# A change to a kernel

A Trainium2 kernel in Tile for eight cores. Each change is traced through the code before it is run; then its result is given, and at the end why.

## The inputs

From the reference program:

~~~python
D_MODEL = 1024
BATCH = 1
SEQ = 256
DEPTH = 2
N_MEM = 256
BLOCK_Q = 128
EPS = 1e-6
ROPE_THETA = 10000.0
DA_HEADS = 4
DA_DIM = 64
DA_QK = DA_HEADS * 2 * DA_DIM
DA_V = DA_HEADS * 2 * DA_DIM
SB_HEADS = 4
SB_DIM = 128
SB_W = SB_HEADS * SB_DIM
GD_HEADS = 4
GD_DIM = 128
GD_W = GD_HEADS * GD_DIM
GD_CONV = 4
GD_CHUNK = 64
N_BRANCH = 3
IN_SPLITS = (DA_QK, DA_QK, DA_V, SB_W, SB_W, SB_W, GD_W, GD_W, GD_W, GD_W, GD_HEADS, GD_HEADS, N_BRANCH * D_MODEL)
D_IN = 2 * DA_QK + DA_V + 3 * SB_W + 4 * GD_W + 2 * GD_HEADS + N_BRANCH * D_MODEL
X_HEADS = 4
X_DIM = 128
X_W = X_HEADS * X_DIM
D_FF_DENSE = 2816
N_EXPERTS = 8
TOP_K = 2
D_FF_EXPERT = 3584
N_DENSE_LAYERS = (DEPTH + 1) // 2
N_MOE_LAYERS = DEPTH // 2
kernel_name = 'hybrid_diff_stickbreak_deltanet_moe'
~~~

The reference program's inputs, by name, type and shape, before any split over the cores:

~~~text
x: bfloat16 [1, 256, 1024]
mem: bfloat16 [1, 256, 1024]
norm_mix: bfloat16 [2, 1024]
w_in: bfloat16 [2, 1024, 8200]
gd_conv: bfloat16 [2, 4, 1536]
lam_q1: bfloat16 [2, 64]
lam_k1: bfloat16 [2, 64]
lam_q2: bfloat16 [2, 64]
lam_k2: bfloat16 [2, 64]
da_subln: bfloat16 [2, 128]
gd_a_log: bfloat16 [2, 4]
gd_dt_bias: bfloat16 [2, 4]
gd_norm: bfloat16 [2, 128]
w_br_a: bfloat16 [2, 512, 1024]
w_br_b: bfloat16 [2, 512, 1024]
w_br_c: bfloat16 [2, 512, 1024]
w_out: bfloat16 [2, 1024, 1024]
norm_x: bfloat16 [2, 1024]
norm_mem: bfloat16 [2, 1024]
w_q_x: bfloat16 [2, 1024, 512]
w_kv_x: bfloat16 [2, 1024, 1024]
w_o_x: bfloat16 [2, 512, 1024]
norm_ffn: bfloat16 [2, 1024]
w_gate_dense: bfloat16 [1, 1024, 2816]
w_up_dense: bfloat16 [1, 1024, 2816]
w_down_dense: bfloat16 [1, 2816, 1024]
w_router: bfloat16 [1, 1024, 8]
w_gate_exp: bfloat16 [1, 8, 1024, 3584]
w_up_exp: bfloat16 [1, 8, 1024, 3584]
w_down_exp: bfloat16 [1, 8, 3584, 1024]
norm_final: bfloat16 [1024]
~~~

## The kernel

This version passes the check below. Parts that the changes do not touch are left out, as marked.

~~~python
import math
import numpy as np
import ml_dtypes
import concourse.bass as bass
import concourse.tile as tile
from concourse import mybir
BF = mybir.dt.bfloat16
F16 = mybir.dt.float16
F32 = mybir.dt.float32
I32 = mybir.dt.int32
A = mybir.AluOpType
AF = mybir.ActivationFunctionType
AX = mybir.AxisListType
ALL = ("core_a", "core_b", "hbm")
GRP = [list(range(8))]
EPS = 1e-6
NEG = -1.0e30
RS128 = 128.0 ** -0.5
def input_shard_spec():
    return {
        "w_br_a": (None, None, ALL),
        "w_br_b": (None, None, ALL),
# ... lines 23 to 36 left out
def _tables():
# ... lines 38 to 46 left out
        same = (i[:, None] // (2 * s)) == (i[None, :] // (2 * s))
# ... lines 48 to 63 left out
    C = np.zeros((128, 256), np.float32)
    S = np.zeros((128, 256), np.float32)
    for p in range(128):
        C[p] = c[:, p % 32]
# ... lines 68 to 70 left out
    t["iota"] = np.tile(np.arange(256, dtype=np.float32)[None], (128, 1))
    t["eye8"] = np.eye(8, dtype=np.float32)
    return t
def kernel(tc, ins, outs):
# ... lines 75 to 82 left out
    def table(name, dt):
        key = (name, dt)
        if key not in tb:
            arr = tabs[name]
            if dt == BF:
                arr = arr.astype(ml_dtypes.bfloat16)
            elif dt == F16:
                arr = arr.astype(np.float16)
            tb[key] = nc.inline_tensor(np.ascontiguousarray(arr), name=f"tab_{name}_{dt.name if hasattr(dt, 'name') else dt}".replace(".", "_"))
        return tb[key]
    from contextlib import ExitStack
    es = ExitStack()
    with es:
        reg = es.enter_context(tc.sbuf_pool(name="reg", bufs=1))
        pp = es.enter_context(tc.psum_pool(name="ps", bufs=4))
        flip = [0]
        def PS(shape, dt=F32, tag=None):
            if tag is None:
                flip[0] ^= 1
                tag = "go"[flip[0]]
            return pp.tile(shape, dt, tag="ps" + tag, name="ps" + tag)
        def PG(shape, dt=F32):
            return PS(shape, dt, "g")
        def PO(shape, dt=F32):
            return PS(shape, dt, "o")
        KB = 1024
        SLOT = 24 * KB
        BYTES = {BF: 2, F16: 2, F32: 4, I32: 4}
        def R(shape, dt, name, off):
            return reg.tile(shape, dt, name=name, offset=off)
        class Area:
            def __init__(self, base, limit):
                self.base, self.cur, self.limit, self.memo = base, base, limit, {}
            def __call__(self, shape, dt, name, tag=None):
                tag = tag or name
# ... lines 118 to 120 left out
                n = (n + 31) // 32 * 32
                if tag not in self.memo:
                    self.memo[tag] = (self.cur, n)
                    self.cur += n
                    assert self.cur <= self.limit, (name, self.cur, self.limit)
                off, size = self.memo[tag]
                assert n <= size, (name, n, size)
                return R(shape, dt, name, off)
        LOW = 7 * SLOT
        TOP = LOW + 39 * KB + 768
        CT = Area(LOW, LOW + 11 * KB)
        MA = Area(LOW + 11 * KB, TOP)
        MIX = Area(5 * SLOT, 7 * SLOT)
        FFA = Area(5 * SLOT, 7 * SLOT)
        agC = MA([128, 8, 296], BF, "agC0", "agC")
        MB = Area(LOW + 11 * KB + 4736, TOP)
        AG = {"agA", "agB", "agC", "agD"}
        class _W:
            cur = MIX
        area = _W()
        def W(shape, dt, name, tag=None):
            if tag in AG and area.cur is not MB or tag == "agC":
                return MA(shape, dt, name, tag)
            return area.cur(shape, dt, name, tag)
        mm = nc.tensor.matmul
        act = nc.scalar.activation
        V = nc.vector
        G = nc.gpsimd
        nc.scalar.preload_act_table_set("natural_log_exp_and_others")
        def after(ins, prev):
            tc.add_manual_dep(ins.ins, prev.ins.name, mybir.DependencyInfo(mybir.DependencyClass.Sync, mybir.DependencyReason.DATA), reason="pace")
        pace = []
        def bulk(out, in_, depth=3):
            d = nc.sync.dma_start(out=out, in_=in_)
            if len(pace) >= depth:
                after(d, pace[-depth])
            pace.append(d)
# ... lines 158 to 160 left out
        U = CT([128, 128], F32, "U")
        lneg = MA([128, 128], F32, "lneg")
        lvl = MA([128, 7, 128], F16, "lvl")
        msb = MA([128, 2, 128], BF, "msb")
        mda = MA([128, 256], BF, "mda")
        rope = MA([128, 512], F32, "rope")
        iota = CT([128, 256], F32, "iota")
        onesb = CT([128, 128], BF, "onesb")
        onesf = CT([128, 256], F32, "onesf")
        onehot = CT([128, 8], F32, "onehot")
        epsc = CT([128, 1], F32, "epsc")
        onec = CT([128, 1], F32, "onec")
        cb = MA([128, 4, 128], BF, "cb")
        rows = R([8, 128], BF, "rows", 4 * SLOT + 12 * KB + 0)
        rowb = R([25, 128], BF, "rowb", 4 * SLOT + 12 * KB + 256)
        rowc = R([24, 128], BF, "rowc", 4 * SLOT + 12 * KB + 512)
        gt = CT([128, 33], F32, "gt")
        gtc = CT([128, 24], F32, "gtc")
        lamv = MIX([128, 4, 2, 64], BF, "lamv")
        lamp = MIX([128, 2, 2, 64], F32, "lamp")
        lams = MIX([128, 2, 2], F32, "lams")
        neglam = MA([128, 2], F32, "neglam")
        subg = MA([128, 2], F32, "subg")
        alog = MA([128, 2, 2], BF, "alog")
        nexpA = MA([128, 2], F32, "nexpA")
        sgn = MA([128, 2, 2], F32, "sgn")
        dtv = MA([128, 2, 2, 2], F32, "dtv")
        gfin = CT([128, 1024], BF, "gfin")
        wr = CT([128, 8], BF, "wr")
        wrf = CT([128, 8], F32, "wrf")
        diag = MA([128, 12, 128], F16, "diag")
        xin = R([128, 2, 1024], BF, "xin", 3 * SLOT)
        memin = R([128, 2, 1024], BF, "memin", 3 * SLOT + 4 * KB)
        memg = [R([128, 8, 256], F16, "memg%d" % l, 3 * SLOT + 8 * KB + l * 4 * KB) for l in range(2)]
        xg0 = R([128, 8, 256], F16, "xg0", 3 * SLOT + 16 * KB)
        xown = R([128, 2, 128], BF, "xown", 3 * SLOT + 20 * KB)
        S = nc.sync
        S.dma_start(out=rows[0:8, :], in_=ins["norm_mix"][0].rearrange("(a p) -> a p", p=128))
        for b in range(2):
            S.dma_start(out=xin[:, b, :], in_=ins["x"][0, b * 128:(b + 1) * 128, :])
        S.dma_start(out=cb[:], in_=table("cb", BF)[:, :].rearrange("p (a q) -> p a q", a=4))
        for s3 in (1, 0, 2):
            S.dma_start(out=rowc[s3 * 4:s3 * 4 + 4, :], in_=ins["gd_conv"][0, :, bass.ds(s3 * 512 + g * 128, 128)])
        for l in range(2):
            G.dma_start(out=alog[:, 0, l:l + 1], in_=ins["gd_a_log"][l:l + 1, bass.ds(g, 1)].to_broadcast([128, 1]))
            G.dma_start(out=alog[:, 1, l:l + 1], in_=ins["gd_dt_bias"][l:l + 1, bass.ds(g, 1)].to_broadcast([128, 1]))
        G.dma_start(out=rowb[0:16, :], in_=ins["norm_mem"][:, :].rearrange("l (a p) -> (l a) p", p=128))
        G.dma_start(out=rowb[16:18, :], in_=ins["da_subln"][:, :])
        G.dma_start(out=rowb[18:20, :], in_=ins["gd_norm"][:, :])
        G.dma_start(out=rowb[20:21, :], in_=ins["norm_mix"][1:2, bass.ds(pid * 128, 128)])
        G.dma_start(out=rowb[21:23, :], in_=ins["norm_x"][:, :])
        G.dma_start(out=rowb[23:25, :], in_=ins["norm_ffn"][:, :])
# ... lines 213 to 220 left out
        def load_layer_win(l, base):
            d = {}
            DM = (lambda out, in_: bulk(out, in_, 2)) if l else (lambda out, in_: nc.sync.dma_start(out=out, in_=in_))
            wgd = R([128, 4, 8, 128], BF, f"wgd{l}", base)
            wab = R([128, 8, 8], BF, f"wab{l}", base + 8 * KB)
            wv = R([128, 8, 2, 128], BF, f"wv{l}", base + 8 * KB + 128)
            wsb = R([128, 2, 8, 128], BF, f"wsb{l}", base + 12 * KB + 128)
            wda = R([128, 2, 8, 128], BF, f"wda{l}", base + 16 * KB + 128)
            wga = R([128, 3, 8, 128], BF, f"wga{l}", base + 20 * KB + 128)
            wdsw = R([128, 2, 8, 128], BF, f"wdsw{l}", base + 26 * KB + 128)
            def ld(dst, off):
                DM(out=dst, in_=win[l, :, bass.ds(off, 128)].rearrange("(k p) n -> p k n", p=128))
            for i, o in enumerate((3584, 3072)):
                ld(wgd[:, i], o + g * 128)
            if l == 0:
                nc.sync.dma_start(out=lvl[:], in_=table("lvl", F16)[:, :, :])
            DM(out=wab[:], in_=win[l, :, 5120:5128].rearrange("(k p) n -> p k n", p=128))
            ld(wgd[:, 2], 4096 + g * 128)
            ld(wsb[:, 0], 1536 + g * 128)
            ld(wsb[:, 1], 2048 + g * 128)
            if l == 0:
                nc.sync.dma_start(out=msb[:], in_=table("msb", BF)[hs, :].rearrange("p (b q) -> p b q", b=2))
            ld(wv[:, :, 0, :], 2560 + g * 128)
            ld(wv[:, :, 1, :], 1024 + g * 128)
            if l == 0:
                nc.sync.dma_start(out=rope[:], in_=table("rope", F32)[:, :])
                nc.sync.dma_start(out=mda[:], in_=table("mda", BF)[hs, :])
                for i, nme in enumerate(("lam_q1", "lam_k1", "lam_q2", "lam_k2")):
                    nc.sync.dma_start(out=lamv[:, i], in_=ins[nme][:, :].rearrange("l d -> (l d)").unsqueeze(0).to_broadcast([128, 128]).rearrange("p (l d) -> p l d", l=2))
            ld(wda[:, 0], 0 + g * 128)
            ld(wda[:, 1], 512 + g * 128)
            ld(wgd[:, 3], 4608 + g * 128)
            d.update(wgd=wgd, wab=wab, wv=wv, wsb=wsb, wda=wda, wga=wga, wdsw=wdsw, ldg=lambda: [ld(wga[:, i], 5128 + i * 1024 + pid * 128) for i in range(3)])
            return d
        def load_layer_small(l, base):
            d = {}
            DM = (lambda out, in_: bulk(out, in_, 2)) if l else (lambda out, in_: nc.sync.dma_start(out=out, in_=in_))
            wbr = R([128, 3, 4, 128], BF, f"wbr{l}", base)
            wo = R([128, 8, 128], BF, f"wo{l}", base + 3 * KB)
            wq = R([128, 8, 128], BF, f"wq{l}", base + 5 * KB)
            wox = R([128, 4, 128], BF, f"wox{l}", base + 7 * KB)
            for i, nme in enumerate(("w_br_a", "w_br_b", "w_br_c")):
                DM(out=wbr[:, i], in_=ins[nme][l].rearrange("(k p) n -> p k n", p=128))
            DM(out=wo[:], in_=ins["w_out"][l].rearrange("(k p) n -> p k n", p=128))
            DM(out=wq[:], in_=ins["w_q_x"][l].rearrange("(k p) n -> p k n", p=128))
            DM(out=wox[:], in_=ins["w_o_x"][l].rearrange("(k p) n -> p k n", p=128))
            d.update(wbr=wbr, wo=wo, wq=wq, wox=wox)
            return d
        def load_wkv(l):
            wkv = R([128, 2, 8, 128], BF, f"wkv{l}", 4 * SLOT + 4 * KB + l * 4 * KB)
            for i in range(2):
                nc.sync.dma_start(out=wkv[:, i], in_=ins["w_kv_x"][l, :, bass.ds(i * 512 + g * 128, 128)].rearrange("(k p) n -> p k n", p=128))
            return wkv
        lw[0] = load_layer_win(0, 0)
        V.memset(onesb[:], 1.0)
# ... lines 276 to 281 left out
        lw[0]["ldg"]()
        lw[0].update(load_layer_small(0, 32 * KB))
        S.dma_start(out=xown[:], in_=ins["x"][0, :, bass.ds(pid * 128, 128)].rearrange("(b p) d -> p b d", p=128))
        nc.sync.dma_start(out=memin[:], in_=ins["mem"][0].rearrange("(b p) d -> p b d", p=128))
        wkvs = [load_wkv(0), load_wkv(1)]
        FC = [(0, 128), (128, 128), (256, 96)]
        wfg = R([128, 8, 352], BF, "wfg", 2 * SLOT)
        wfu = R([128, 8, 352], BF, "wfu", 2 * SLOT + 5632)
        wfd = R([128, 3, 1024], BF, "wfd", 2 * SLOT + 11264)
        nc.sync.dma_start(out=wfg[:], in_=ins["w_gate_dense"][0].rearrange("(k p) n -> p k n", p=128))
        nc.sync.dma_start(out=wfu[:], in_=ins["w_up_dense"][0].rearrange("(k p) n -> p k n", p=128))
        for i, (o, n) in enumerate(FC):
            nc.sync.dma_start(out=wfd[0:n, i, :], in_=ins["w_down_dense"][0, o:o + n, :])
        S.dma_start(out=onehot[:], in_=table("eye8", F32)[bass.ds(pid, 1), :].to_broadcast([128, 8]))
        S.dma_start(out=iota[:], in_=table("iota", F32)[:, :])
        S.dma_start(out=gfin[:], in_=ins["norm_final"][:].unsqueeze(0).to_broadcast([128, 1024]))
        S.dma_start(out=wr[:], in_=ins["w_router"][0])
        for l in (1,):
            for s3 in range(3):
                S.dma_start(out=rowc[l * 12 + s3 * 4:l * 12 + s3 * 4 + 4, :], in_=ins["gd_conv"][l, :, bass.ds(s3 * 512 + g * 128, 128)])
        def moe_load(i):
            sl = [4, 3, 2, 0, 1, 5, 6][i]
            a = R([128, 8, 512], BF, f"mg{i}", sl * SLOT)
            b = R([128, 8, 512], BF, f"mu{i}", sl * SLOT + 8 * KB)
            c = R([128, 4, 1024], BF, f"md{i}", sl * SLOT + 16 * KB)
            for q in range(4):
                bulk(a[:, q * 2:q * 2 + 2], ins["w_gate_exp"][0, 0, q * 256:(q + 1) * 256, i * 512:(i + 1) * 512].rearrange("(k p) n -> p k n", p=128))
            for q in range(4):
                bulk(b[:, q * 2:q * 2 + 2], ins["w_up_exp"][0, 0, q * 256:(q + 1) * 256, i * 512:(i + 1) * 512].rearrange("(k p) n -> p k n", p=128))
            for q in range(4):
                bulk(c[:, q], ins["w_down_exp"][0, 0, i * 512 + q * 128:i * 512 + (q + 1) * 128, :])
            mg_.append(a), mu_.append(b), md_.append(c)
        mg_, mu_, md_ = [], [], []
        psg = PG([128, 8], BF)
        nc.tensor.transpose(psg[:], rows[:], identb[0:8, 0:8])
        V.tensor_copy(gt[:, 0:8], psg[:])
        def gains_conv(l):
            ps = PO([128, 24], BF)
            if l == 0:
                nc.tensor.transpose(ps[:, 0:12], rowc[0:12, :], identb[0:12, 0:12])
            else:
                nc.tensor.transpose(ps[:, 0:24], rowc[0:24, :], identb[0:24, 0:24])
            V.tensor_copy(gtc[:, l * 12:l * 12 + 12], ps[:, l * 12:l * 12 + 12])
        def gains_b():
            ps = PO([128, 25], BF)
            nc.tensor.transpose(ps[:], rowb[:], identb[0:25, 0:25])
            V.tensor_copy(gt[:, 8:33], ps[:])
        def gcol(i):
            return gt[:, i:i + 1]
        def rsqrt_act(dst, src, scale):
            act(dst, src, AF.Ln, bias=epsc[:], scale=scale)
            act(dst, dst, AF.Exp, scale=-0.5)
        def sigmoid_act(dst, yc, n=128):
            act(dst, yc, AF.Exp, scale=-1.0)
            act(dst, dst, AF.Ln, bias=onec[0:n])
            act(dst, dst, AF.Exp, scale=-1.0)
        def bcast_rstd(rtok, dst):
            ps = PS([128, 2, 128])
            for b in range(2):
                dg = W([128, 128], F32, "dg", "dg%d" % b)
                V.tensor_scalar(dg[:], identf[:], rtok[:, b:b + 1], None, op0=A.mult)
                mm(ps[:, b, :], onesf[:, 0:128], dg[:], start=True, stop=True)
            V.tensor_copy(dst[:], ps[:].rearrange("p b q -> p (b q)"))
        cnt = [0]
        def exchange(dst, src, pat, kind):
            with tc.collective(replica_groups=GRP, shared_outs=[dst], sems=1) as cc:
                (rs,) = cc.sems
                inc = cc.remote_dma_broadcast_einops(dst, src, remote_sem=rs, **{kind: pat})
                cc.wait_inc(rs, inc, acquire=[dst])
        def dt_prep():
            act(nexpA[:], alog[:, 0, :], AF.Exp)
            V.tensor_scalar(nexpA[:], nexpA[:], -1.0, None, op0=A.mult)
            for l in range(2):
                V.tensor_copy(dtv[:, l, :, 0], alog[:, 1, l:l + 1].to_broadcast([128, 2]))
        def lam_prep():
            G.tensor_tensor(lamp[:], lamv[:, 0:4:2].rearrange("p a l d -> p l a d"), lamv[:, 1:4:2].rearrange("p a l d -> p l a d"), op=A.mult)
            V.tensor_reduce(lams[:], lamp[:], axis=AX.X, op=A.add)
            act(lams[:], lams[:], AF.Exp)
            V.tensor_tensor(neglam[:], lams[:, :, 1], lams[:, :, 0], op=A.subtract)
            LI = [0.8 - 0.6 * math.exp(-0.3 * l) for l in range(2)]
            for l in range(2):
                V.tensor_scalar(neglam[:, l:l + 1], neglam[:, l:l + 1], -LI[l], None, op0=A.add)
                V.tensor_scalar(subg[:, l:l + 1], gcol(24 + l), 1.0 - LI[l], None, op0=A.mult)
        mssq = W([128, 2], F32, "mssq")
        mjunk = R([128, 1024], BF, "mjunk", 4 * SLOT)
        mrt = MA([128, 2], F32, "mrt")
        mrb = W([128, 256], F32, "mrb")
        kT = MA([128, 2, 256], F16, "kT")
        vM = MA([128, 2, 2, 128], F16, "vM")
        def mem_prep():
            for b in range(2):
                act(mjunk[:], memin[:, b, :], AF.Square, accum_out=mssq[:, b:b + 1])
            rsqrt_act(mrt[:], mssq[:], 1.0 / 1024)
            bcast_rstd(mrt, mrb)
            for k in range(8):
                ps = PO([128, 2, 128], BF)
                for b in range(2):
                    nc.tensor.transpose(ps[:, b, :], memin[:, b, k * 128:(k + 1) * 128], identb[:])
                V.tensor_scalar(memg[0][:, k, :], ps[:].rearrange("p b q -> p (b q)"), gcol(8 + k), None, op0=A.mult)
                act(memg[1][:, k, :], ps[:].rearrange("p b q -> p (b q)"), AF.Copy, scale=gcol(16 + k))
        def mem_kv(l):
            w = wkvs[l]
            ps = PS([128, 256])
            for k in range(8):
                mm(ps[:], w[:, 0, k, :], memg[l][:, k, :], start=(k == 0), stop=(k == 7))
            V.tensor_tensor(kT[:, l, :], ps[:], mrb[:], op=A.mult)
            for b in range(2):
                ps = PS([128, 128])
                for k in range(8):
                    mm(ps[:], memg[l][:, k, b * 128:(b + 1) * 128], w[:, 1, k, :], start=(k == 0), stop=(k == 7))
                act(vM[:, l, b, :], ps[:], AF.Copy, scale=mrt[:, b:b + 1])
# ... lines 393 to 395 left out
        xssq = W([128, 2], F32, "xssq")
        xjunk = R([128, 1024], BF, "xjunk", 4 * SLOT + 2 * KB)
        for b in range(2):
            act(xjunk[:], xin[:, b, :], AF.Square, accum_out=xssq[:, b:b + 1])
        for k in range(8):
            ps = PS([128, 2, 128], BF)
            for b in range(2):
                nc.tensor.transpose(ps[:, b, :], xin[:, b, k * 128:(k + 1) * 128], identb[:])
            if k in (2, 5):
                act(xg0[:, k, :], ps[:].rearrange("p b q -> p (b q)"), AF.Copy, scale=gcol(k))
            else:
                V.tensor_scalar(xg0[:, k, :], ps[:].rearrange("p b q -> p (b q)"), gcol(k), None, op0=A.mult)
        rsqrt_act(rt[:], xssq[:], 1.0 / 1024)
        bcast_rstd(rt, rb)
        gains_conv(0)
        def own_x():
            ps = PO([128, 2, 128], BF)
            for b in range(2):
                nc.tensor.transpose(ps[:, b, :], xown[:, b, :], identb[:])
            V.tensor_copy(xs[:], ps[:].rearrange("p b q -> p (b q)"))
        pre = MA([128, 3, 260], F16, "pre")
        V.memset(pre[:, :, 0:4], 0.0)
        qz = MA([128, 2, 128], F16, "qz")
        V.memset(qz[:], 0.0)
        def mixer(l, xall, fill=None, mid=None):
            w = lw[l]
            wgd, wab, wv, wsb, wda, wga, wdsw = (w[n] for n in ("wgd", "wab", "wv", "wsb", "wda", "wga", "wdsw"))
            def xgk(k):
                return xall[:, k, :]
            for s3 in (1, 0, 2):
                for j in range(4):
                    (V if j % 2 and l == 0 else G).tensor_scalar(diag[:, s3 * 4 + j, :], identh[:], gtc[:, l * 12 + s3 * 4 + j:l * 12 + s3 * 4 + j + 1], None, op0=A.mult)
            def proj(wt, pool=PO, own=False):
                ps = pool([128, 128 if own else 256])
                for k in range(8):
                    mm(ps[:], wt[:, k, :], xgk(k)[:, hs] if own else xgk(k), start=(k == 0), stop=(k == 7))
                return ps
            yc = [W([128, 256], F32, "yc%d" % i) for i in range(3)]
            sg = [W([128, 256], F32, "sc%d" % i) for i in range(3)]
            def conv(i):
                ps = proj(wgd[:, i], PG)
                V.tensor_tensor(pre[:, i, 4:260], ps[:], rb[:], op=A.mult)
                s3 = (1, 0, 2)[i]
                pc = PG([128, 256])
                for j in range(4):
                    mm(pc[:], diag[:, s3 * 4 + j, :], pre[:, i, 1 + j:257 + j], start=(j == 0), stop=(j == 3))
                V.tensor_scalar(yc[i][:], pc[:], -44.0, None, op0=A.max)
            def l2n(i):
                y = yc[i]
                V.tensor_tensor(y[:], y[:], sg[i][:], op=A.mult)
                sq = W([128, 256], BF, "sq%d" % i)
                V.tensor_tensor(sq[:], y[:], y[:], op=A.mult)
                psn = PG([128, 256])
                mm(psn[:], onesb[:], sq[:], start=True, stop=True)
                rsqrt_act(sg[i][:], psn[:], 1.0)
            conv(0)
            ab2 = W([128, 8, 2], BF, "ab2")
            V.tensor_copy(ab2[:], wab[:, :, bass.ds(g, 2, 4)])
            psab = PG([128, 2, 2])
            for b in range(2):
                for k in range(8):
                    mm(psab[:, b, :], xgk(k)[:, b * 128:(b + 1) * 128], ab2[:, k, :], start=(k == 0), stop=(k == 7))
            sigmoid_act(sg[0][:], yc[0][:])
            yab = W([128, 2, 2], F32, "yab")
            sab = W([128, 2, 2], F32, "sab")
# ... lines 461 to 465 left out
            act(sab[:], sab[:], AF.Ln, bias=onec[:])
            V.scalar_tensor_tensor(sab[:], yab[:], 0.0, sab[:], op0=A.max, op1=A.add)
            gc = W([128, 2], F32, "gc")
            V.tensor_scalar(gc[:], sab[:, :, 0], nexpA[:, l:l + 1], None, op0=A.mult)
# ... lines 470 to 473 left out
            l2n(0)
            psj = PG([128, 2])
            mm(psj[:, 0:1], U[:], gc[:, 0:1], start=True, stop=True)
            mm(psj[:, 1:2], onesf[:, 0:128], gc[:, 0:1], start=True, stop=False)
            mm(psj[:, 1:2], U[:], gc[:, 1:2], start=False, stop=True)
            bj = W([128, 2], F32, "bj")
            V.scalar_tensor_tensor(bj[:], sab[:, :, 1], -1.0, psj[:], op0=A.mult, op1=A.subtract)
            psE = PG([128, 3, 128])
            mm(psE[:, 0, :], gbc[:, 0, :], U[:], start=True, stop=False)
            mm(psE[:, 0, :], identb[:], mtri, start=False, stop=True)
# ... lines 484 to 488 left out
            E = W([128, 3, 128], F32, "E")
            act(E[:, 0:2, :], psE[:, 0:2, :], AF.Exp, bias=bj[:, 0:1])
            act(E[:, 2, :], psE[:, 2, :], AF.Exp, bias=bj[:, 1:2])
            kn = W([128, 256], F16, "kn")
            V.tensor_tensor(kn[:], yc[0][:], sg[0][:], op=A.mult)
            psG = PG([128, 3, 128])
            mm(psG[:, 0:2, :], kn[:, 0:128], kn[:], start=True, stop=True)
            mm(psG[:, 2, :], kn[:, 128:256], kn[:, 128:256], start=True, stop=True)
            NT = W([128, 3, 128], F16, "NT")
            V.scalar_tensor_tensor(NT[:], psG[:], -1.0, E[:], op0=A.mult, op1=A.mult)
            NTd = NT[:, 0:3:2, :]
            TT = W([128, 2, 128], F16, "TTa")
# ... lines 501 to 503 left out
            for k in range(6):
                (V if k == 0 else G).tensor_tensor(NTm[:, k], NTd, lvl[:, k + 1:k + 2, :].to_broadcast([128, 2, 128]), op=A.mult)
            sigmoid_act(sg[1][:], yc[1][:])
            l2n(1)
            qn = W([128, 256], F16, "qn")
            V.scalar_tensor_tensor(qn[:], yc[1][:], RS128, sg[1][:], op0=A.mult, op1=A.mult)
            conv(2)
            sigmoid_act(sg[2][:], yc[2][:])
            vT = W([128, 256], F16, "vT")
            V.tensor_tensor(vT[:], yc[2][:], sg[2][:], op=A.mult)
            pst = PG([128, 2, 128], F16)
            for b in range(2):
                nc.tensor.transpose(pst[:, b, :], TT[:, b, :], identh[:])
            T = W([128, 2, 128], F16, "Ta")
            V.tensor_copy(T[:], pst[:])
            def ev(dst, ps):
                V.tensor_copy(dst[:, 0, :], ps[:, 0, :])
                act(dst[:, 1, :], ps[:, 1, :], AF.Copy)
            for k in range(6):
                psX = PG([128, 2, 128])
                for b in range(2):
                    mm(psX[:, b, :], NTm[:, k, b, :], T[:, b, :], start=True, stop=True)
                X = W([128, 2, 128], F16, "X", "X%d" % (k % 2))
# ... lines 527 to 537 left out
                if k < 5:
                    T = W([128, 2, 128], F16, "T", "T%s" % ("b" if k % 2 == 0 else "a"))
                    ev(T, psT)
                TT = W([128, 2, 128], F16, "TT", "TT%s" % ("b" if k % 2 == 0 else "a"))
# ... lines 542 to 550 left out
            AT = W([128, 3, 128], F16, "AT")
# ... lines 552 to 706 left out
        def send_x(gi, dt, tag):
            snd = CT([128, 132], F32, "snd" + tag, "snd")
            act(snd[:, 0:128].bitcast(dt), xs[:], AF.Copy, scale=gcol(gi))
            V.tensor_tensor(sqx[:], xs[:], xs[:], op=A.mult)
            ps = PS([128, 2])
            for b in range(2):
                mm(ps[:, b:b + 1], sqx[:, b * 128:(b + 1) * 128], onesb[:, 0:1], start=True, stop=True)
            V.memset(snd[:, 130:132], 0.0)
            V.tensor_copy(snd[:, 128:130], ps[:])
            rcv = W([128, 8, 132], F32, "rcv" + tag, "agC")
            exchange(rcv[:], snd[:], "R p f -> S p R f", "repeat")
            ss = W([128, 2], F32, "ss")
            V.tensor_reduce(ss[:], rcv[:, :, 128:130].rearrange("p r b -> p b r"), axis=AX.X, op=A.add)
            rsqrt_act(rt[:], ss[:], 1.0 / 1024)
            return rcv[:, :, 0:128].bitcast(dt)
        def xattn(l, rcv, dt):
            w = lw[l]
            psq = PS([128, 128])
            for k in range(8):
                mm(psq[:], w["wq"][:, k, :], rcv[:, k, hs], start=(k == 0), stop=(k == 7))
            qx = W([128, 128], dt, "qx%d" % l, "qx")
            V.tensor_copy(qx[:], psq[:])
            psS = PS([128, 256])
            mm(psS[:], qx[:], kT[:, l, :], start=True, stop=True)
            scl = W([128, 1], F32, "scl")
            V.tensor_scalar(scl[:], rt[:, bass.ds(half, 1)], RS128, None, op0=A.mult)
            mx = W([128, 1], F32, "mxx")
            V.tensor_reduce(mx[:], psS[:], axis=AX.X, op=A.max)
            V.scalar_tensor_tensor(mx[:], mx[:], -1.0, scl[:], op0=A.mult, op1=A.mult)
            pe = W([128, 256], F32, "pex")
            sm = W([128, 1], F32, "smx")
            act(pe[:], psS[:], AF.Exp, bias=mx[:], scale=scl[:], accum_out=sm[:])
            V.reciprocal(sm[:], sm[:])
            pn = W([128, 256], F16, "pn")
            V.tensor_scalar(pn[:], pe[:], sm[:], None, op0=A.mult)
            pst = PS([128, 2, 128], F16)
            for b in range(2):
                nc.tensor.transpose(pst[:, b, :], pn[:, b * 128:(b + 1) * 128], identh[:])
            pT = W([128, 2, 128], F16, "pT")
            V.tensor_copy(pT[:], pst[:])
            pso = PS([128, 128])
            for b in range(2):
                mm(pso[:], vM[:, l, b, :], pT[:, b, :], start=(b == 0), stop=(b == 1))
            ox = W([128, 128], F16, "ox")
            V.tensor_copy(ox[:], pso[:])
            oxg = W([128, 8, 128], F16, "oxg", "agA")
            exchange(oxg[:], ox[:], "R p f -> S p R f", "repeat")
            psx = PS([128, 2, 128])
            for h in range(4):
                mm(psx[:], w["wox"][:, h, :], oxg[:, 2 * h:2 * h + 2, :], start=(h == 0), stop=(h == 3))
            V.tensor_tensor(xs[:], xs[:], psx[:].rearrange("p b q -> p (b q)"), op=A.add)
        def ffn0(rcv):
            bcast_rstd(rt, rb)
            hid = W([128, 3, 256], BF, "hid")
            for i, (o, n) in enumerate(FC):
                pg = PS([128, 256])
                pu = PS([128, 256])
                for k in range(8):
                    mm(pg[0:n, :], wfg[:, k, o:o + n], rcv[:, k, :], start=(k == 0), stop=(k == 7))
                for k in range(8):
                    mm(pu[0:n, :], wfu[:, k, o:o + n], rcv[:, k, :], start=(k == 0), stop=(k == 7))
                gN = W([128, 256], F32, "gN", "gN%d" % (i % 2))
                uN = W([128, 256], F32, "uN", "uN%d" % (i % 2))
                V.tensor_tensor(gN[0:n, :], pg[0:n, :], rb[0:n, :], op=A.mult)
                V.tensor_scalar(gN[0:n, :], gN[0:n, :], -44.0, None, op0=A.max)
                gS = W([128, 256], F32, "gS", "gS%d" % (i % 2))
                sigmoid_act(gS[0:n, :], gN[0:n, :], n)
                V.tensor_tensor(gN[0:n, :], gN[0:n, :], gS[0:n, :], op=A.mult)
                V.tensor_tensor(uN[0:n, :], pu[0:n, :], rb[0:n, :], op=A.mult)
                V.tensor_tensor(hid[0:n, i, :], gN[0:n, :], uN[0:n, :], op=A.mult)
            part = W([128, 8, 256], BF, "part", "agB")
            for d in range(0, 8, 2):
                ps = PS([128, 2, 256])
                for dd in range(2):
                    for i, (o, n) in enumerate(FC):
                        mm(ps[:, dd, :], wfd[0:n, i, (d + dd) * 128:(d + dd + 1) * 128], hid[0:n, i, :], start=(i == 0), stop=(i == 2))
                if d % 4 == 0:
                    V.tensor_copy(part[:, d:d + 2, :], ps[:])
                else:
                    act(part[:, d:d + 2, :], ps[:], AF.Copy)
            rp = W([128, 8, 256], BF, "rp", "agA")
            exchange(rp[:], part[:], "R p S f -> S p R f", "rearrange")
            ps = PS([128, 256])
            for r in range(8):
                mm(ps[:], identb[:], rp[:, r, :], start=(r == 0), stop=(r == 7))
            V.tensor_tensor(xs[:], xs[:], ps[:], op=A.add)
        def fill0():
            own_x()
            mem_prep()
            mem_kv(0)
            mem_kv(1)
        def mid0():
            gains_b()
            lam_prep()
        dt_prep()
        mixer(0, xg0[:], fill0, mid0)
        gains_conv(1)
        V.tensor_copy(wrf[:], wr[:])
        lw[1] = load_layer_win(1, 0)
        lw[1]["ldg"]()
        lw[1].update(load_layer_small(1, 32 * KB))
        rcv = send_x(29, F16, "x0")
        xattn(0, rcv, F16)
        rcv = send_x(31, F16, "f0")
        moe_load(0)
        moe_load(1)
        area.cur = FFA
        ffn0(rcv)
        moe_load(2)
        rcv = send_x(28, BF, "m1")
        bcast_rstd(rt, rb)
        area.cur = MIX
        mixer(1, rcv)
        rcv2 = send_x(30, BF, "x1")
        xattn(1, rcv2, BF)
        area.cur = MB
        for i in range(3, 7):
            moe_load(i)
        x2g = W([128, 256], F32, "x2g")
        V.tensor_scalar(x2g[:], xs[:], gcol(32), None, op0=A.mult)
        x2h = W([128, 256], BF, "x2h")
        G.tensor_copy(x2h[:], x2g[:])
        V.tensor_tensor(sqx[:], xs[:], xs[:], op=A.mult)
        snd = CT([128, 148], F32, "sndm", "snd2")
        V.memset(snd[:, 146:148], 0.0)
        psr = PS([128, 2, 9])
        for b in range(2):
            mm(psr[:, b, 0:8], x2g[:, b * 128:(b + 1) * 128], wrf[:], start=True, stop=True)
            mm(psr[:, b, 8:9], sqx[:, b * 128:(b + 1) * 128], onesb[:, 0:1], start=True, stop=True)
        V.tensor_copy(snd[:, 128:146], psr[:].rearrange("p b e -> p (b e)"))
        pst = PS([128, 2, 128], BF)
        for b in range(2):
            nc.tensor.transpose(pst[:, b, :], x2h[:, b * 128:(b + 1) * 128], identb[:])
        act(snd[:, 0:128].bitcast(BF), pst[:].rearrange("p b q -> p (b q)"), AF.Copy)
        rcm = W([128, 8, 148], F32, "rcm", "agC")
        exchange(rcm[:], snd[:], "R p f -> S p R f", "repeat")
        psxt = PS([128, 2, 128])
        for b in range(2):
            nc.tensor.transpose(psxt[:, b, :], xs[:, b * 128:(b + 1) * 128], identf[:])
# ... lines 846 to 853 left out
        for b in range(2):
            V.max(m8[:, b, :], lgs[:, b, :])
        le = W([128, 2, 8], F32, "le")
        V.tensor_tensor(le[:], lgs[:], onehot[:].unsqueeze(1).to_broadcast([128, 2, 8]), op=A.mult)
        l1 = W([128, 2], F32, "l1")
        V.tensor_reduce(l1[:], le[:], axis=AX.X, op=A.add)
        cw = W([128, 6, 2], F32, "cw")
        V.tensor_tensor(cw[:, 0, :], m8[:, :, 1], m8[:, :, 0], op=A.subtract)
        act(cw[:, 0, :], cw[:, 0, :], AF.Exp)
        V.tensor_scalar(cw[:, 1, :], cw[:, 0, :], 1.0, None, op0=A.add)
        V.reciprocal(cw[:, 1, :], cw[:, 1, :])
        V.tensor_tensor(cw[:, 0, :], cw[:, 0, :], cw[:, 1, :], op=A.mult)
        V.tensor_tensor(cw[:, 1, :], cw[:, 1, :], cw[:, 0, :], op=A.subtract)
        V.tensor_tensor(cw[:, 2, :], l1[:], m8[:, :, 0], op=A.is_ge)
        V.tensor_tensor(cw[:, 3, :], l1[:], m8[:, :, 1], op=A.is_ge)
        V.tensor_tensor(cw[:, 1, :], cw[:, 1, :], cw[:, 2, :], op=A.mult)
        V.tensor_tensor(cw[:, 1, :], cw[:, 1, :], cw[:, 0, :], op=A.add)
        V.tensor_tensor(cw[:, 1, :], cw[:, 1, :], cw[:, 3, :], op=A.mult)
        V.tensor_tensor(cw[:, 4, :], rt[:], cw[:, 3, :], op=A.mult)
        psp = PS([128, 4])
        sel = cw[:, 3, :]
        mm(psp[:, 0:1], U[:], sel[:, 0:1], start=True, stop=True)
        mm(psp[:, 1:2], onesf[:, 0:128], sel[:, 0:1], start=True, stop=False)
        mm(psp[:, 1:2], U[:], sel[:, 1:2], start=False, stop=True)
        mm(psp[:, 2:3], onesf[:, 0:128], sel[:, 0:1], start=True, stop=False)
        mm(psp[:, 2:3], onesf[:, 0:128], sel[:, 1:2], start=False, stop=True)
        pos = W([128, 2], F32, "pos")
        V.tensor_scalar(pos[:], psp[:, 0:2], -1.0, None, op0=A.add)
        cnti = W([128, 1], I32, "cnti")
        V.tensor_copy(cnti[:], psp[:, 2:3])
        mpart = W([128, 8, 2, 128], BF, "mpart")
        def moe_block(blk):
            P = W([128, 2, 128], F16, "P")
            Pw = W([128, 2, 128], F16, "Pw")
            for b in range(2):
                V.tensor_scalar(P[:, b, :], iota[:, blk * 128:(blk + 1) * 128], pos[:, b:b + 1], cw[:, 4, b:b + 1], op0=A.is_equal, op1=A.mult)
                V.tensor_scalar(Pw[:, b, :], iota[:, blk * 128:(blk + 1) * 128], pos[:, b:b + 1], cw[:, 1, b:b + 1], op0=A.is_equal, op1=A.mult)
            hg = W([128, 8, 128], BF, "hg")
            for kk in range(2):
                ps = PS([128, 4, 128])
                for k4 in range(4):
                    k = kk * 4 + k4
                    for b in range(2):
                        mm(ps[:, k4, :], rcm[:, k, 0:128].bitcast(BF)[:, b * 128:(b + 1) * 128], P[:, b, :], start=(b == 0), stop=(b == 1))
                (V.tensor_copy if kk == 0 else G_copy)(hg[:, kk * 4:kk * 4 + 4, :], ps[:])
            pst = PS([128, 2, 128], F16)
            for b in range(2):
                nc.tensor.transpose(pst[:, b, :], Pw[:, b, :], identh[:])
            PwT = W([128, 2, 128], F16, "PwT")
            V.tensor_copy(PwT[:], pst[:])
            hidm = W([128, 28, 128], BF, "hidm")
            for i in range(7):
                pg = PO([128, 4, 128])
                pu = PO([128, 4, 128])
                for f in range(4):
                    for k in range(8):
                        mm(pg[:, f, :], mg_[i][:, k, f * 128:(f + 1) * 128], hg[:, k, :], start=(k == 0), stop=(k == 7))
                for f in range(4):
                    for k in range(8):
                        mm(pu[:, f, :], mu_[i][:, k, f * 128:(f + 1) * 128], hg[:, k, :], start=(k == 0), stop=(k == 7))
                sg = W([128, 512], F32, "sg", "sg%d" % (i % 2))
                yg = W([128, 512], F32, "yg", "yg")
                V.tensor_scalar(yg[:], pg[:].rearrange("p f t -> p (f t)"), -44.0, None, op0=A.max)
                sigmoid_act(sg[:], yg[:])
                G.tensor_tensor(sg[:], sg[:], yg[:], op=A.mult)
                V.tensor_tensor(hidm[:, i * 4:i * 4 + 4, :].rearrange("p f t -> p (f t)"), sg[:], pu[:].rearrange("p f t -> p (f t)"), op=A.mult)
            psy = [PG([128, 512]), PG([128, 512])]
            for i in range(7):
                for f in range(4):
                    for n in range(2):
                        mm(psy[n][:], hidm[:, i * 4 + f, :], md_[i][:, f, n * 512:(n + 1) * 512], start=(i == 0 and f == 0), stop=(i == 6 and f == 3))
            y = W([128, 1024], BF, "y", "hg")
            V.tensor_copy(y[:, 0:512], psy[0][:])
            act(y[:, 512:1024], psy[1][:], AF.Copy)
            for b in range(2):
                for n in range(2):
                    ps = PS([128, 4, 128])
                    mm(ps[:].rearrange("p f t -> p (f t)"), PwT[:, b, :], y[:, n * 512:(n + 1) * 512], start=True, stop=True)
                    dst = mpart[:, n * 4:n * 4 + 4, b, :]
                    if blk == 0:
                        (V.tensor_copy if n == 0 else G_copy)(dst, ps[:])
                    else:
                        V.tensor_tensor(dst, dst, ps[:], op=A.add)
        def G_copy(o, i):
            act(o, i, AF.Copy)
        moe_block(0)
        cv = nc.values_load(cnti[0:1, 0:1], min_val=0, max_val=256)
        with tc.If(cv > 128):
            moe_block(1)
        nc.scalar.preload_act_table_set("natural_log_exp_and_others")
        rpm = R([128, 8, 2, 128], BF, "rpm", 0)
        exchange(rpm[:].rearrange("p r b f -> p r (b f)"), mpart[:].rearrange("p r b f -> p r (b f)"), "R p S f -> S p R f", "rearrange")
        ps = PS([128, 256])
        for r in range(8):
            mm(ps[:], identb[:], rpm[:, r].rearrange("p b f -> p (b f)"), start=(r == 0), stop=(r == 7))
        V.tensor_tensor(xtok[:].rearrange("p b f -> p (b f)"), xtok[:].rearrange("p b f -> p (b f)"), ps[:], op=A.add)
        fs = CT([128, 132], F32, "fs", "snd")
        V.memset(fs[:, 130:132], 0.0)
        G.tensor_copy(fs[:, 0:128].bitcast(BF), xtok[:].rearrange("p b f -> p (b f)"))
        fj = W([128, 2, 128], F32, "fj")
        fss = W([128, 2], F32, "fss")
        for b in range(2):
            act(fj[:, b, :], xtok[:, b, :], AF.Square, accum_out=fss[:, b:b + 1])
        V.tensor_copy(fs[:, 128:130], fss[:])
        fr = R([128, 8, 132], F32, "fr", 8 * KB)
        exchange(fr[:], fs[:], "R p f -> S p R f", "repeat")
        V.tensor_reduce(fss[:], fr[:, :, 128:130].rearrange("p r b -> p b r"), axis=AX.X, op=A.add)
        rsqrt_act(rt[:], fss[:], 1.0 / 1024)
        fo = R([128, 2, 1024], BF, "fo", 16 * KB)
        for b in range(2):
            V.scalar_tensor_tensor(fo[:, b, :].rearrange("p (r f) -> p r f", r=8), fr[:, :, b * 64:(b + 1) * 64].bitcast(BF), rt[:, b:b + 1], gfin[:].rearrange("p (r f) -> p r f", r=8), op0=A.mult, op1=A.mult)
            nc.sync.dma_start(out=out[0, b * 128:(b + 1) * 128, :], in_=fo[:, b, :])
~~~

## The check

Each version is built for the chip and then run in the instruction-level simulator with its race detector on. The run must end, and the outputs must be finite and agree with the reference within bounds. A version can fail by a data race, a semaphore race, a deadlock, NaN or inf, wrong values, a read of memory that it has not written, or a refusal by the build. The simulator fills memory that was never written with NaN and refuses most reads of bytes that still belong to an earlier tile. Tile gives a tile its slot at its first write; tiles of one tag take their slots in the order in which the code first writes them, while other ready work may be reordered; a deadlock over slots is found when the kernel is built.

## Change 1, to the kernel above

~~~diff
--- before.py
+++ after.py
@@ -188,7 +188,9 @@
         gfin = CT([128, 1024], BF, "gfin")
         wr = CT([128, 8], BF, "wr")
         wrf = CT([128, 8], F32, "wrf")
-        diag = MA([128, 12, 128], F16, "diag")
+        MA.memo["diag"] = (MA.cur, 3 * KB)
+        XA = Area(MA.cur, MA.cur + 3 * KB)
+        MA.cur += 3 * KB
         xin = R([128, 2, 1024], BF, "xin", 3 * SLOT)
         memin = R([128, 2, 1024], BF, "memin", 3 * SLOT + 4 * KB)
         memg = [R([128, 8, 256], F16, "memg%d" % l, 3 * SLOT + 8 * KB + l * 4 * KB) for l in range(2)]
@@ -300,7 +302,7 @@
             for s3 in range(3):
                 S.dma_start(out=rowc[l * 12 + s3 * 4:l * 12 + s3 * 4 + 4, :], in_=ins["gd_conv"][l, :, bass.ds(s3 * 512 + g * 128, 128)])
         def moe_load(i):
-            sl = [4, 3, 2, 0, 1, 5, 6][i]
+            sl = [4, 3, 2, 0, 5, 6, 1][i]
             a = R([128, 8, 512], BF, f"mg{i}", sl * SLOT)
             b = R([128, 8, 512], BF, f"mu{i}", sl * SLOT + 8 * KB)
             c = R([128, 4, 1024], BF, f"md{i}", sl * SLOT + 16 * KB)
@@ -422,6 +424,7 @@
             wgd, wab, wv, wsb, wda, wga, wdsw = (w[n] for n in ("wgd", "wab", "wv", "wsb", "wda", "wga", "wdsw"))
             def xgk(k):
                 return xall[:, k, :]
+            diag = MA([128, 12, 128], F16, "diag%d" % l, "diag")
             for s3 in (1, 0, 2):
                 for j in range(4):
                     (V if j % 2 and l == 0 else G).tensor_scalar(diag[:, s3 * 4 + j, :], identh[:], gtc[:, l * 12 + s3 * 4 + j:l * 12 + s3 * 4 + j + 1], None, op0=A.mult)
@@ -805,6 +808,7 @@
         lw[1] = load_layer_win(1, 0)
         lw[1]["ldg"]()
         lw[1].update(load_layer_small(1, 32 * KB))
+        area.cur = XA
         rcv = send_x(29, F16, "x0")
         xattn(0, rcv, F16)
         rcv = send_x(31, F16, "f0")
@@ -813,15 +817,19 @@
         area.cur = FFA
         ffn0(rcv)
         moe_load(2)
+        area.cur = XA
         rcv = send_x(28, BF, "m1")
+        area.cur = MIX
         bcast_rstd(rt, rb)
-        area.cur = MIX
         mixer(1, rcv)
+        moe_load(3)
+        area.cur = XA
         rcv2 = send_x(30, BF, "x1")
+        moe_load(4)
+        moe_load(5)
         xattn(1, rcv2, BF)
         area.cur = MB
-        for i in range(3, 7):
-            moe_load(i)
+        moe_load(6)
         x2g = W([128, 256], F32, "x2g")
         V.tensor_scalar(x2g[:], xs[:], gcol(32), None, op0=A.mult)
         x2h = W([128, 256], BF, "x2h")
@@ -882,64 +890,71 @@
         cnti = W([128, 1], I32, "cnti")
         V.tensor_copy(cnti[:], psp[:, 2:3])
         mpart = W([128, 8, 2, 128], BF, "mpart")
-        def moe_block(blk):
+        hg = W([128, 8, 128], BF, "hg")
+        PwT = W([128, 2, 128], F16, "PwT")
+        def moe_gather(blk):
             P = W([128, 2, 128], F16, "P")
             Pw = W([128, 2, 128], F16, "Pw")
             for b in range(2):
                 V.tensor_scalar(P[:, b, :], iota[:, blk * 128:(blk + 1) * 128], pos[:, b:b + 1], cw[:, 4, b:b + 1], op0=A.is_equal, op1=A.mult)
-                V.tensor_scalar(Pw[:, b, :], iota[:, blk * 128:(blk + 1) * 128], pos[:, b:b + 1], cw[:, 1, b:b + 1], op0=A.is_equal, op1=A.mult)
-            hg = W([128, 8, 128], BF, "hg")
             for kk in range(2):
-                ps = PS([128, 4, 128])
+                ps = PO([128, 4, 128])
                 for k4 in range(4):
                     k = kk * 4 + k4
                     for b in range(2):
                         mm(ps[:, k4, :], rcm[:, k, 0:128].bitcast(BF)[:, b * 128:(b + 1) * 128], P[:, b, :], start=(b == 0), stop=(b == 1))
                 (V.tensor_copy if kk == 0 else G_copy)(hg[:, kk * 4:kk * 4 + 4, :], ps[:])
-            pst = PS([128, 2, 128], F16)
+            for b in range(2):
+                V.tensor_scalar(Pw[:, b, :], iota[:, blk * 128:(blk + 1) * 128], pos[:, b:b + 1], cw[:, 1, b:b + 1], op0=A.is_equal, op1=A.mult)
+            pst = PG([128, 2, 128], F16)
             for b in range(2):
                 nc.tensor.transpose(pst[:, b, :], Pw[:, b, :], identh[:])
-            PwT = W([128, 2, 128], F16, "PwT")
             V.tensor_copy(PwT[:], pst[:])
-            hidm = W([128, 28, 128], BF, "hidm")
+        def moe_ffn(blk, hg, PwT, C):
+            hidm = W([128, 28, C], BF, "hidm")
             for i in range(7):
-                pg = PO([128, 4, 128])
-                pu = PO([128, 4, 128])
+                pg = PO([128, 4, C])
+                pu = PO([128, 4, C])
                 for f in range(4):
                     for k in range(8):
-                        mm(pg[:, f, :], mg_[i][:, k, f * 128:(f + 1) * 128], hg[:, k, :], start=(k == 0), stop=(k == 7))
+                        mm(pg[:, f, :], mg_[i][:, k, f * 128:(f + 1) * 128], hg[:, k, 0:C], start=(k == 0), stop=(k == 7))
                 for f in range(4):
                     for k in range(8):
-                        mm(pu[:, f, :], mu_[i][:, k, f * 128:(f + 1) * 128], hg[:, k, :], start=(k == 0), stop=(k == 7))
-                sg = W([128, 512], F32, "sg", "sg%d" % (i % 2))
-                yg = W([128, 512], F32, "yg", "yg")
-                V.tensor_scalar(yg[:], pg[:].rearrange("p f t -> p (f t)"), -44.0, None, op0=A.max)
-                sigmoid_act(sg[:], yg[:])
-                G.tensor_tensor(sg[:], sg[:], yg[:], op=A.mult)
-                V.tensor_tensor(hidm[:, i * 4:i * 4 + 4, :].rearrange("p f t -> p (f t)"), sg[:], pu[:].rearrange("p f t -> p (f t)"), op=A.mult)
-            psy = [PG([128, 512]), PG([128, 512])]
+                        mm(pu[:, f, :], mu_[i][:, k, f * 128:(f + 1) * 128], hg[:, k, 0:C], start=(k == 0), stop=(k == 7))
+                sg = W([128, 4, C], F32, "sg", "sg%d" % (i % 2))
+                act(sg[:], pg[:], AF.Silu)
+                V.tensor_tensor(hidm[:, i * 4:i * 4 + 4, :], sg[:], pu[:], op=A.mult)
+            psy = [PG([C, 512]), PG([C, 512])]
             for i in range(7):
                 for f in range(4):
                     for n in range(2):
                         mm(psy[n][:], hidm[:, i * 4 + f, :], md_[i][:, f, n * 512:(n + 1) * 512], start=(i == 0 and f == 0), stop=(i == 6 and f == 3))
-            y = W([128, 1024], BF, "y", "hg")
+            y = W([C, 1024], BF, "y")
             V.tensor_copy(y[:, 0:512], psy[0][:])
             act(y[:, 512:1024], psy[1][:], AF.Copy)
-            for b in range(2):
-                for n in range(2):
-                    ps = PS([128, 4, 128])
-                    mm(ps[:].rearrange("p f t -> p (f t)"), PwT[:, b, :], y[:, n * 512:(n + 1) * 512], start=True, stop=True)
+            for n in range(2):
+                for b in range(2):
+                    ps = PO([128, 4, 128])
+                    mm(ps[:].rearrange("p f t -> p (f t)"), PwT[0:C, b, :], y[:, n * 512:(n + 1) * 512], start=True, stop=True)
                     dst = mpart[:, n * 4:n * 4 + 4, b, :]
                     if blk == 0:
-                        (V.tensor_copy if n == 0 else G_copy)(dst, ps[:])
+                        (V.tensor_copy if b == 0 else G_copy)(dst, ps[:])
                     else:
                         V.tensor_tensor(dst, dst, ps[:], op=A.add)
         def G_copy(o, i):
             act(o, i, AF.Copy)
-        moe_block(0)
         cv = nc.values_load(cnti[0:1, 0:1], min_val=0, max_val=256)
-        with tc.If(cv > 128):
-            moe_block(1)
+        moe_gather(0)
+        with tc.If(cv > 96) as cond:
+            nc.scalar.preload_act_table_set("silu_and_others")
+            moe_ffn(0, hg, PwT, 128)
+            with tc.If(cv > 128):
+                nc.scalar.preload_act_table_set("silu_and_others")
+                moe_gather(1)
+                moe_ffn(1, hg, PwT, 128)
+        with cond.Else():
+            nc.scalar.preload_act_table_set("silu_and_others")
+            moe_ffn(0, hg, PwT, 96)
         nc.scalar.preload_act_table_set("natural_log_exp_and_others")
         rpm = R([128, 8, 2, 128], BF, "rpm", 0)
         exchange(rpm[:].rearrange("p r b f -> p r (b f)"), mpart[:].rearrange("p r b f -> p r (b f)"), "R p S f -> S p R f", "rearrange")
~~~

### Trace

1. The hunks, in order.
 - `diag` is no longer allocated once. `MA.memo["diag"]` reserves 3 KB at `MA.cur`, and `XA` is an Area over the same 3 KB.
 - `moe_load` slot order becomes `[4, 3, 2, 0, 5, 6, 1]`.
 - `mixer` makes its own `diag%d` tile on tag `diag`.
 - `area.cur = XA` now covers `send_x`/`xattn` of layer 0, `send_x(28)`, `send_x(30)` and `xattn(1)`. `moe_load(3..5)` move earlier and `moe_load(6)` stays after `xattn(1)`.
 - `moe_block` is split into `moe_gather` and `moe_ffn(blk, hg, PwT, C)`. Silu replaces the three-step sigmoid, `y` gets its own tag, and PSUM tags become explicit.
 - One `If` becomes `If(cv > 96)` / nested `If(cv > 128)` / `Else`, each with a table preload.

2. Does XA hold what goes into it? `rcv` has tag agC and `oxg` has tag agA. `W` sends both to MA, because XA is not MB.
 - `send_x` leaves `ss`: 8 bytes, padded to 32.
 - `xattn` adds qx 256, scl 32, mxx 32, pex 1024, smx 32, pn 512, pT 512 and ox 256.
 - Sum: 32+256+32+32+1024+32+512+512+256 = 2688, against a limit of 3072.
 - The second and third `ss` use the memo again. It fits with 384 bytes spare, taking `__call__`'s left-out size line as free bytes per partition.
 - `diag` is 12×128×2 = 3072 bytes, exactly the memo size, so its assert holds. MA grows by the same 3072 as before.

3. Can XA tiles meet a live diag?
 - `diag0` is written in `mixer(0)`, and its reads are in conv(0), conv(1), conv(2). XA is first used by `ss` in `send_x(29)`, after `mixer(0)` returns.
 - `diag1` is a new tile, and G writes all 12 of its columns (`l == 0` is false, so V takes none). The XA tiles before it end with the `ss` of `send_x(28)`, whose last reader is `rsqrt_act(rt[:], ss[:], ...)`. The matmuls of conv then read `diag1` under that name.
 - The `ss` of `send_x(30)` follows the last conv of `mixer(1)`.
 - All are tiles of `reg` at overlapping offsets, so Tile orders the new first write after the old accessors. No later access names an old tile, and no old accessor depends on a later tile. No cycle and no stale read.

4. Do the moved loads overwrite live weights? The slot size is 24 KB.
 - `load_layer_win(1, 0)` runs from 0 to 30 KB+128. `load_layer_small(1, 32 KB)` puts wbr, wo, wq and wox at 32 to 40 KB, that is, in slot 1.
 - `moe_load(3)` takes slot 0 after `mixer(1)`, and overlaps wgd..wga, which are mixer weights. wq and wox, read by `xattn(1)`, are untouched.
 - `moe_load(6)` takes slot 1, and is emitted after `xattn(1)`.
 - The lists are appended in order 0..6, so `mg_[i]` still matches expert columns `i*512`.

5. Do `moe_load(4)` and `moe_load(5)`, in slots 5 and 6, hit something that `xattn(1)` uses?
 - MIX spans those slots. `xattn(1)` now allocates in XA, except oxg (agA, in MA), and its other operands are rcv (agC), kT and vM (MA), identh (CT), wq and wox (slot 1), rt and xs.
 - The allocation lines of rt, xs and sqx are left out. The passing code uses all three after its loads of slots 5 and 6 with no new tile made, so they likely lie elsewhere.
 - `mrb` and `mssq` in MIX are last read in `fill0`. The `dg` tiles of `bcast_rstd` come under MIX after `area.cur = MIX`. This closes.

6. Could the earlier loads stall the queue for ever? For the `moe_load` DMAs, `bulk` makes each wait for the third before it, an earlier DMA. The other waits are for releases by mixer(1) or earlier instructions, or by `xattn(1)` for `moe_load(6)`, which is emitted after it. Every edge points backwards, so there is no cycle.
 - Final reuse: `rpm`, `fr` and `fo` cover 0 to 20 KB of slot 0, now mg3, mu3 and md3, whose readers are inside `moe_ffn`. These are tile dependencies as before.

7. MB space. The area is 39·1024+768−11·1024−4736 = 24704 bytes.
 - Removed: `yg`, 2048. Added: `y` on its own tag, 2048 (it formerly shared `hg`). hg, PwT, P, Pw, hidm (7168) and sg0/sg1 (2×2048) keep their sizes.
 - The net change is 0, so the assert behaves as in the passing code.
 - The C=128 bodies are traced first, so memos are made at full size. The C=96 tiles (hidm 5376, sg 1536) satisfy `n <= size`.

8. Gather. hg and PwT are created outside and first written by `moe_gather(0)`, before the If. `G_copy` is defined before that call. P is written before its matmuls, and Pw before its transposes. For kk=0 and kk=1, each PO bank holds four sequential groups, and 4×128×4 = 2048 bytes is one bank. `hg[:, 0:4]` and `hg[:, 4:8]` are both filled.

9. C=96 operands.
 - `pg[:, f, :]` starts at f·384 bytes, and the last ends at 1536, inside a bank. Each f group finishes its k=0..7 before the next start. The Trainium skill's PSUM page says a start clears bits over the whole bank and not data, so completed sums survive.
 - `psy` is [96, 512], M=96 being three whole quadrants. `y` is [96, 1024]. The last matmul contracts `PwT[0:96]` with y over 96 partitions from 0, and writes all 128 output rows.
 - With cv ≤ 96, selected positions are 0..95. Unselected tokens have weight 0 through `cw[:, 3]`. Nothing is lost.

10. PSUM slots. Each tag has 4 buffers, 8 banks in all. pg and pu use two o slots per trip: i=0 takes two, i=1 two, i=2 waits for i=0's readers Silu and the multiply, and i=6 likewise. psy takes two g slots, released by the copies to y. The multiply has one PSUM input, pu, with sg in SBUF. pg and pu are different banks, so ACT reading pg does not meet DVE reading pu.

11. Activation sets. Does each branch have Silu loaded? Each branch preloads `silu_and_others` before its activations, and natural_log is restored after the Else for `rsqrt_act`. The ScalarE page lists Silu as a function and puts copy in every set, covering `G_copy`. It does not name this set, so the name remains a small open point. Silu of finite sums needs no −44 clamp, which served the explicit Exp.

12. Branches. `Else` directly follows the outer If, with the nested If inside it. For cv=64, Else writes all of mpart: n=0,1 × b=0,1, four blocks of [128, 4, 128]. For cv=110, If does the same. For cv=200, the nested gather rewrites hg and PwT after the first ffn's readers, and the second `moe_ffn` adds into mpart. Every path writes mpart before the exchange. `cv` is loaded after `cnti` is written.

13. Weighing. No fault was found. The riskiest new accesses are the early writes of slots 5 and 6 beside `xattn(1)`, closed by `area.cur = XA` before `send_x(30)`; and the C=96 path, closed by `PwT[0:C, b, :]` with y of 96 rows. What remains open is the builder's handling of the set name and of tiles first written in branches. A pass is forecast.

Verdict before the run: it passes the check (chance of passing: 84 in 100).

### Result

The version passed the check.

## Why change 1 passed

A near version deadlocked:

~~~text
concourse.bass_interp.DeadlockException: Deadlock detected!
Tile hg_2746 (needed by I-2740, BassTileConditionalBlock from kernel.py::952) is waiting for a slot of tag 'offset=195136 bytes=2048 bufs=1 align_bytes=32' of pool 'reg' (bufs=1); all of that tag's slots are held by hg_2153.
If the tiles on a line above must be live at the same time, raise bufs= for their tag or give some of them another tag.
If tiles on the same bytes must be live at the same time, give one of them other bytes, for example with offset= or a larger ring window.
[cut]
~~~

From that version to this one:

~~~diff
--- before.py
+++ after.py
@@ -891,4 +891,6 @@
         V.tensor_copy(cnti[:], psp[:, 2:3])
         mpart = W([128, 8, 2, 128], BF, "mpart")
+        hg = W([128, 8, 128], BF, "hg")
+        PwT = W([128, 2, 128], F16, "PwT")
         def moe_gather(blk):
             P = W([128, 2, 128], F16, "P")
@@ -896,5 +898,4 @@
             for b in range(2):
                 V.tensor_scalar(P[:, b, :], iota[:, blk * 128:(blk + 1) * 128], pos[:, b:b + 1], cw[:, 4, b:b + 1], op0=A.is_equal, op1=A.mult)
-            hg = W([128, 8, 128], BF, "hg")
             for kk in range(2):
                 ps = PO([128, 4, 128])
@@ -909,7 +910,5 @@
             for b in range(2):
                 nc.tensor.transpose(pst[:, b, :], Pw[:, b, :], identh[:])
-            PwT = W([128, 2, 128], F16, "PwT")
             V.tensor_copy(PwT[:], pst[:])
-            return hg, PwT
         def moe_ffn(blk, hg, PwT, C):
             hidm = W([128, 28, C], BF, "hidm")
@@ -946,5 +945,5 @@
             act(o, i, AF.Copy)
         cv = nc.values_load(cnti[0:1, 0:1], min_val=0, max_val=256)
-        hg, PwT = moe_gather(0)
+        moe_gather(0)
         with tc.If(cv > 96) as cond:
             nc.scalar.preload_act_table_set("silu_and_others")
@@ -952,6 +951,6 @@
             with tc.If(cv > 128):
                 nc.scalar.preload_act_table_set("silu_and_others")
-                hg2, PwT2 = moe_gather(1)
-                moe_ffn(1, hg2, PwT2, 128)
+                moe_gather(1)
+                moe_ffn(1, hg, PwT, 128)
         with cond.Else():
             nc.scalar.preload_act_table_set("silu_and_others")
~~~

The easiest place to break was `hg`, which is filled before the branch and read inside it. `moe_gather(0)` stands ahead of `tc.If(cv > 96)`, and `moe_gather(1)` refills the same bytes inside the nested arm. This version makes one tile, `hg = W([128, 8, 128], BF, "hg")`, outside both calls, so the second fill is another write to that tile, ordered after the reads of `moe_ffn(0, hg, PwT, 128)`, and no new slot is asked for.

The near version called `W` for `hg` inside `moe_gather`. Its second call gave a second tile at the memoised offset. The message shows hg_2746, needed by a `BassTileConditionalBlock`, waiting for the one slot at 195136 (2048 bytes, which is 8×128×2), held by hg_2153. Tile schedules an If as one discrete unit, and a tile's release depends on all its accessors. Line 952 of the near version is the nested `with tc.If(cv > 128):`, the block that makes the new `hg`. hg_2153 is read in both arms of the outer If, so it could be released only after the outer unit, while the nested block inside that unit needed the slot for hg_2746. That cycle follows from the message and that rule together. `PwT` had the same pattern, though the message names only `hg`.

P, Pw, `hidm`, `sg` and `y` do not keep an outside tile alive into the block.

The trace in hindsight. The forecast was right, but the decisive risk was only partly reached. Step 8 noted "hg and PwT are created outside" and step 12 that the nested gather rewrites them; neither tested slot release across the If, the point the near version fails on. Step 6 looked for cycles only in the loads.

Step 7, "hg, PwT, P, Pw, hidm (7168) and sg0/sg1 (2×2048) keep their sizes" is right in sizes, and the removed `yg` (512×4 = 2048) against `y` (1024×2 = 2048) balances. The sum 2688 in step 2 recounts; that step names only the second and third `ss`, but four `send_x` calls run under XA and the fourth reuses the same memo, so the sum stands.

Step 5 rested on left-out allocations, step 2 on part of `__call__`. The pass settles the set name and the branch tiles for the build and the simulator only; the chip was not run.

To carry over. When a tile filled before a Tile `If` is read inside it, check whether any arm asks for a new tile on the same single-slot bytes; rewriting the one outer tile needs no second slot.
